# A change to a kernel

A Trainium2 kernel in raw Bass. Each change is traced through the code before it is run; then its result is given, and at the end why.

## The inputs

From the reference program:

~~~python
D_MODEL = 1024
BATCH = 1
SEQ = 512
DEPTH = 2
N_MIXERS = 2
N_HGRN_LAYERS = (DEPTH + 1) // 2
N_ATTN_LAYERS = DEPTH // 2
HGRN_EXPAND = 128
HGRN_HEADS = D_MODEL // HGRN_EXPAND
HGRN_KEY_DIM = HGRN_EXPAND
HGRN_VAL_DIM = D_MODEL // HGRN_HEADS
HGRN_QK_WIDTH = HGRN_HEADS * HGRN_KEY_DIM
HGRN_V_WIDTH = HGRN_HEADS * HGRN_VAL_DIM
HGRN_IN_WIDTH = 2 * HGRN_QK_WIDTH + 2 * HGRN_V_WIDTH
HGRN_CHUNK = 64
ATTN_HEAD_DIM = 128
DILATED_GROUPS = ((128, 1), (512, 4), (2048, 16))
HEADS_PER_GROUP = 4
N_GROUPS = len(DILATED_GROUPS)
ATTN_HEADS = HEADS_PER_GROUP * N_GROUPS
ATTN_WIDTH = ATTN_HEADS * ATTN_HEAD_DIM
ROPE_THETA = 10000.0
D_FF = ((8 * D_MODEL // 3 + 255) // 256) * 256
NORM_EPS = 1e-6
DEPTH_2 = 1
D_RNN = D_MODEL
RG_HEADS = 4
RG_BLOCK = D_RNN // RG_HEADS
RG_C = 8.0
CONV4_WIDTH = 4
D_CONV = D_MODEL
CONV3_WIDTH = 3
D_FF_2 = ((8 * D_MODEL + 3 * 256 - 1) // (3 * 256)) * 256
PLE_DIM = 256
EPS = 1e-6
W_IN = sum(IN_SPLITS)
_drawn_inputs = setup_inputs
def setup_inputs(seed=0):
    out = dict(first_inputs(seed))
    for name, value in second_inputs(seed + 1).items():
        if name != "x":
            out[name + "_2"] = value
    return out
def setup_inputs(seed=0):
    import zlib
    import numpy as np
    out = dict(_drawn_inputs(seed))
    spreads = {}
    factors = {'hgrn_out_norm': 3.08,
     'b_rg_r_2': 61.482,
     'b_rg_i_2': 32.893,
     'g_ple_2': 7.301,
     'norm_ffn': 3.586,
     'attn_w_qkv': 3.229,
     'attn_w_out': 3.226}
    for name, (base, spread) in spreads.items():
        noise = np.random.default_rng([zlib.crc32(name.encode()), seed]).standard_normal(out[name].shape)
        drawn = base * np.exp(spread * noise) if base else spread * noise
        out[name] = __import__('jax').numpy.asarray(drawn.astype(out[name].dtype))
    for name, factor in factors.items():
        out[name] = (out[name] * factor).astype(out[name].dtype)
    return out
~~~

## The kernel

This version passes the check below. Parts that the changes do not touch are left out, as marked.

~~~python
from contextlib import ExitStack
import numpy as np
import concourse.bass as bass
from concourse import mybir
F32 = mybir.dt.float32
F32R = mybir.dt.float32r
U8 = mybir.dt.uint8
ALU = mybir.AluOpType
ACT = mybir.ActivationFunctionType
AX_X = mybir.AxisListType.X
P = 128
S = 512
DM = 1024
KC = DM // P
DFF = 2816
FT = DFF // P
TT = S // P
HG = 8
AH = 12
GH = 4
PLE = 256
# ... lines 22 to 27 stand in the diff
MASKED = -1e30
RG_C = 8.0
V_NORM = 0
V_LB = V_NORM + 9 * KC
V_HG = V_LB + 3 * KC
V_C4W = V_HG + 1
V_C4B = V_C4W + 4 * KC
V_BR = V_C4B + KC
V_BI = V_BR + KC
V_LAM = V_BI + KC
V_C3W = V_LAM + KC
V_ALL = V_C3W + 3 * KC
def panel_plan():
    at, first = 0, {}
    for name, n in (("f", 4), ("q", 4), ("i", 4), ("g", 4), ("hgrn_out", 4),
                    ("up0", FT), ("down0", 12),
                    ("a0", 6), ("a1", 4), ("a2", 4), ("v1", 2), ("v2", 2), ("attn_out", 8),
                    ("up1", FT), ("down1", 12),
                    ("rx", 4), ("cx", 8), ("rg", 2), ("bg", 8), ("yg", 8), ("rg_out", 4),
                    ("up2", FT), ("down2", 12), ("ple", 1), ("gate", 4)):
        first[name] = at
        at += n
    first["end"] = at
    return first
def group_plan():
    at, first = 0, {}
    for name, n in (("f", 4), ("q", 4), ("i", 4), ("g", 4), ("hgrn_out", 4),
                    ("up0", FT), ("down0", 4),
                    ("a0", 6), ("a1", 4), ("a2", 4), ("v1", 2), ("v2", 2), ("attn_out", 4),
                    ("up1", FT), ("down1", 4),
                    ("rx", 4), ("cx", 8), ("rg", 8), ("bg", 8), ("yg", 8), ("rg_out", 4),
                    ("up2", FT), ("down2", 4), ("ple", 4), ("gate", 4)):
        first[name] = at
        at += n
    return first
SQ0 = [KC * m for m in range(5)] + [KC * (m + 1) for m in range(5, 8)]
GAIN = [V_NORM + KC * m for m in range(5)] + [V_NORM + KC * (m + 1) for m in range(5, 8)]
TWIN = 4
OUT_SPLIT = 6
PAN = panel_plan()
GRP = group_plan()
PAIRS = HG // 2
STEPS = len(LEVELS) + 1
def mixer_order():
    f, q, i, g = PAN["f"], PAN["q"], PAN["i"], PAN["g"]
    order = [f, q, i, i + 1, i + 2, i + 3]
    for k in range(1, PAIRS):
        order += [f + k, q + k, g + k - 1]
    return order + [g + PAIRS - 1]
MIX = mixer_order()
HOUT = len(MIX)
def at_f(p):
    return 6 + 3 * (p - 1) if p else 0
def at_q(p):
    return at_f(p) + 1
def at_g(p):
    return 8 + 3 * p if p < PAIRS - 1 else HOUT - 1
class Chain:
    def __init__(self, eng, sem):
        self.eng, self.sem, self.base, self.k, self.i, self.per = eng, sem, 0, 0, None, 0
    def now(self):
        return self.base + self.k if self.i is None else self.per * self.i + (self.base + self.k)
    def step(self, ins):
        ins.then_inc(self.sem, 1)
        self.k += 1
    def settle(self):
        self.eng.wait_ge(self.sem, self.now())
    def link(self, ins):
        self.step(ins)
        self.settle()
    def enter(self, i, per):
        self.base += self.k
        self.k, self.i, self.per = 0, i, per
    def leave(self, n):
        assert self.k == self.per, f"{self.k} steps in the body, {self.per} stated"
        self.base += self.per * n
        self.k, self.i = 0, None
FIRST_CUTS = (0, 2, 4, KC)
FAC_LO = 32
def build(nc, wall, x_t, p_t, vecs_d, ident_d, cs_d, lmask_d, amask_d, sel_d, out_t):
    with ExitStack() as ctx:
        UNIT = 4 * S
        def sb(name, shape, dt=F32):
            return ctx.enter_context(nc.sbuf_tensor(name, shape, dt))
        def sem(name):
            return ctx.enter_context(nc.semaphore(name))
# ... lines 114 to 126 left out
        ones = sb("ones", [P, P])
        ident = sb("ident", [P, P])
# ... lines 129 to 132 left out
        lmask = sb("lmask", [P, len(LEVELS) + 1, P], U8)
# ... lines 134 to 156 left out
        key = [place(f"key{e}", "a", 20 + 2 * e, [P, 2 * S]) for e in range(2)]
# ... lines 158 to 160 left out
        scores_of_pair = [place(f"score_pair{e}", "a", 40 + 2 * e, [P, 2 * S]) for e in range(2)]
        scores = [scores_of_pair[n // 2][:, (n % 2) * S:(n % 2 + 1) * S] for n in range(4)]
        lmask_f = place("lmask_f", "a", 41, [P, len(LEVELS) + 1, P])
# ... lines 164 to 192 left out
        PB = [ctx.enter_context(nc.psum_tensor(f"bank{i}", [P, S], F32)) for i in range(8)]
        MS = PB[4]
        def pair(g):
            return PB[2 * (g % 2)], PB[2 * (g % 2) + 1]
        def token_bank(n_th, t):
            return PB[6 + t] if n_th == 0 and t < 2 else PB[4 + t] if n_th == 2 and t >= 2 else PB[t]
# ... lines 199 to 213 left out
        masks_ready = sem("masks_ready")
# ... lines 215 to 247 left out
        lev_free = sem("lev_free")
# ... lines 249 to 318 left out
        def vec_i(first, i, step, s):
            return vecs[:, bass.ds(i * step + (first + s), 1)]
        def span_of(l):
            return 1 << (l - 1)
        def decay_at(p, l):
# ... lines 324 to 326 left out
            at = 2 * S - 4 * S // m
            return decay[p % 2][:, at:at + 2 * S // m]
        def halves_of(t, l):
            m = span_of(l)
            b = t.rearrange("p (n c) -> p n c", c=2 * m)
            return b[:, :, 0:m], b[:, :, m:2 * m]
# ... lines 333 to 335 left out
        def level_mask(l):
            m = span_of(l)
            t = lmask[:, LEVELS.index(m), :].rearrange("p (a n c) -> p a n c", a=1, c=2 * m)[:, :, :, m:2 * m]
            return t.to_broadcast([P, 2 * TT, P // (2 * m), m])
        def level_bank(l):
            return PB[5 + l % 2]
        def ends_of(p, l):
            t = decay_at(p, l).rearrange("p (n two) -> p n two", two=2)
            to = [P, S // span_of(l), span_of(l)]
            return t[:, :, 0:1].to_broadcast(to), t[:, :, 1:2].to_broadcast(to)
        def tail_bank(hd):
            return PB[5] if hd == HG - 1 else PB[7]
        def root_bank(hd):
            return PB[6] if hd == HG - 1 else MS
        def key_bank(hd):
            return PB[hd - 1] if hd >= HG - 2 else tail_bank(hd)
# ... lines 352 to 359 left out
        def score_bank(hd):
            return PB[5] if hd < GH else PB[5 + hd % 2]
        def turn_bank(hd):
            return PB[7] if hd < GH or hd % 2 == 0 else MS
        def weigh_bank(hd):
            return PB[7] if hd < GH else PB[(4, 5, 6, 7, 2, 3, 2, 3)[hd - GH]]
        def factor_bank(hd):
            return PB[(5, 6, 7, 4)[hd % 4]]
# ... lines 368 to 371 left out
        def row_bank(g):
            t = PB[5 + g][0:GH, :]
# ... lines 374 to 382 left out
        def rg_banks(q):
            return [PB[n] for n in ((4, 5), (6, 7), (0, 1), (2, 3))[q]]
        def tokens(t):
            return slice(t * S // 2, (t + 1) * S // 2)
        def part_bank(t, c):
            return PB[5 + c] if t else pair(GRP["gate"] + 3)[c]
        def sum_bank(t):
            return PB[7] if t else MS
        def ple_banks(q):
            return (PB[5], PB[6]) if q == 2 else pair(GRP["ple"] + q)
        def rx_banks(t):
            return [PB[n] for n in ((0, 1), (2, 3), (6, 7), (4, 5))[t]]
        block = ctx.enter_context(nc.Block())
        @block.sync
        def _(sp):
# ... lines 398 to 421 left out
            sp.dma_start(ident[:], ident_d).then_inc(const_loaded, 16)
# ... lines 423 to 437 left out
            for p in range(PAN["ple"], PAN["end"]):
                at = PAN["end"] - 1 if p == PAN["ple"] else p - 1
                sp.wait_ge(lo_ready, p - 1)
                sp.dma_start(raw[:, p % 2, :], wall[at]).then_inc(raw_loaded[p % 2], 16)
# ... lines 442 to 451 left out
        def _(pool):
            def lo(p, s, i=None):
                q = p if i is None else i * 2 + p
                pool.wait_ge(hi_ready, q + 1)
                for k in range(PANEL // S):
                    c = slice(k * S, (k + 1) * S)
# ... lines 458 to 467 left out
            def lo_piece(p, a, b):
# ... lines 469 to 471 left out
                for k in range(a, b):
                    c = slice(k * S, (k + 1) * S)
# ... lines 474 to 485 left out
            def fold_keys(p, l):
# ... lines 487 to 489 left out
                low = halves_of(key[p % 2], l)[0]
                nc.gpsimd.tensor_tensor(low, low, ends_of(p, l)[1], ALU.mult).then_inc(kend_ready, 1)
            nc.gpsimd.memset(ones[:], 1.0).then_inc(consts_ready, 1)
            nc.gpsimd.memset(sel[:], 0.0).then_inc(consts_ready, 1)
            for k in range(4):
                if k < 3:
                    pool.wait_ge(first_hi, k + 1)
                c = slice(k * S, (k + 1) * S)
# ... lines 498 to 536 left out
        def _(act):
# ... lines 538 to 540 left out
            def conv(p, i=None, step=2):
# ... lines 542 to 546 left out
                else:
                    act.wait_ge(raw_loaded[s], i * (8 * step) + 16 * (p // 2 + s))
                    act.wait_ge(panel_done, i * step + (p - 1))
# ... lines 550 to 571 left out
            def norm_scale(m):
# ... lines 573 to 580 left out
                ch.step(af(rstd[:], MS[:], ACT.Ln, bias=eps[:, 0:1], scale=1.0 / DM))
                if m == 0:
                    ch.step(af(rcol[:, 0:TT], PB[5][:, 0:TT], ACT.Ln, bias=eps[:, 0:1], scale=1.0 / DM))
                ch.settle()
# ... lines 585 to 587 left out
            def column_scale():
                act.wait_ge(columns_done, 1)
                for n, bank in enumerate((PB[5], MS)):
                    af(rcol[:, n * TT:(n + 1) * TT], bank[:].rearrange("p (k c) -> p k c", c=P)[:, :, 0], ACT.Copy)\
# ... lines 592 to 619 left out
            ch.link(af(eps[:], ones[:, 0:1], ACT.Copy, scale=EPS))
# ... lines 621 to 678 left out
            def root_log(hd):
# ... lines 680 to 682 left out
                ch.step(af(root_of(hd)[:], root_bank(hd)[:], ACT.Ln, bias=eps[:, 0:1], scale=1.0 / P))
            def root_exp(hd):
                ch.settle()
# ... lines 686 to 689 left out
            def tail(hd, step):
                if step == 0:
                    keys_by_token(hd)
                elif step == 2:
                    head_squares(hd)
                elif step == 3:
# ... lines 696 to 739 left out
            def halves(g, t):
                for c in range(2):
                    bank = pair(GRP[f"a{g}"] + t)[c]
                    act.wait_ge(qk_ready, 4 * g + t)
                    af(rot[0:64, c, :], bank[64:128, :], ACT.Copy)
                    af(rot[64:128, c, :], bank[0:64, :], ACT.Copy).then_inc(rot_ready, 1)
# ... lines 746 to 957 left out
        def _(dve):
# ... lines 959 to 1005 left out
                        ch.link(cp(act_hi[:, i * 2 + s, :], un[:, s, :]))
                        tt(act_lo[:, i * 2 + s, :], un[:, s, :], act_hi[:, i * 2 + s, :].bitcast(F32),
                           ALU.subtract).then_inc(act_ready, 1)
                ch.leave(FT // 2)
                if f == 2:
                    dve.wait_ge(p_loaded, 16)
                    ch.link(cp(p_hi[:], un[:]))
                    tt(p_lo[:], un[:], p_hi[:].bitcast(F32), ALU.subtract).then_inc(pf_ready, 1)
                residual(PAN[f"down{f}"], GRP[f"down{f}"], 3, r, m + 1)
            dve.wait_ge(vecs_loaded, 16)
            for j in range(KC):
                lower(0, j)
            row = [vecs[:, V_LB + KC * k:V_LB + KC * (k + 1)] for k in range(3)]
            lam = vecs[:, V_LAM:V_LAM + KC]
            ch.link(tt(lb[:, 3, :], row[0], row[1], ALU.max))
            ch.link(tt(lb[:, 3, :], lb[:, 3, :], row[2], ALU.max))
            for k in range(3):
                ins = tt(lb[:, k, :], row[k], lb[:, 3, :], ALU.subtract)
            ins.then_inc(lb_in, 1)
            ch.link(ts(spl[:, 2, :], lam, -1.0, None, ALU.mult))
            ch.link(ts(spl[:, 0, :], spl[:, 2, :], 0.0, None, ALU.max))
            tt(spl[:, 1, :], lam, spl[:, 2, :], ALU.min).then_inc(lb_in, 1)
            for j in range(KC):
                sums(0, j)
            twin = vecs[:, GAIN[TWIN] + KC:GAIN[TWIN] + 2 * KC]
            tt(twin, vecs[:, GAIN[TWIN]:GAIN[TWIN] + KC], twin, ALU.mult).then_inc(gains_joined, 1)
            dve.wait_ge(lb_exp, 1)
            ch.link(tt(lb[:, 3, :], lb[:, 0, :], lb[:, 1, :], ALU.add))
            ch.link(tt(lb[:, 3, :], lb[:, 3, :], lb[:, 2, :], ALU.add))
            ch.link(nc.vector.reciprocal(lb[:, 4, :], lb[:, 3, :]))
            ch.link(tt(lb[:, 0, :], lb[:, 0, :], lb[:, 4, :], ALU.mult))
            ch.link(ts(lb[:, 1, :], lb[:, 0, :], -1.0, 1.0, ALU.mult, ALU.add))
            dve.wait_ge(rstd_ready, 1)
            def both_scaled(n, t, ready, before):
                for c in range(2):
                    ins = tt(t[:, c * S:(c + 1) * S], pair(n)[c][:], rstd[:], ALU.mult)
                ins.then_inc(ready, 1)
                dve.wait_ge(ready, before + 1)
                dve.sem_inc(group_free, 1)
            def forget_in(p):
                dve.wait_ge(panel_done, at_f(p) + 1)
                if p:
                    dve.wait_ge(kend_ready, (STEPS - 1) * (p - 1) + 1)
                    dve.wait_ge(decay_made, (STEPS - 1) * (p - 1) + 1)
                both_scaled(at_f(p), forget, fin_ready, p)
            def forgets(p):
                dve.wait_ge(fsig_ready, p + 1)
                for a in range(2):
                    t = forget[:, a * S:(a + 1) * S]
                    ins = ts(t, t, lb[:, 1, 2 * p + a:2 * p + a + 1], lb[:, 0, 2 * p + a:2 * p + a + 1], ALU.mult, ALU.add)
                ins.then_inc(forget_ready, 1)
            def keys(p):
                dve.wait_ge(forget_ready, p + 1)
                if p > 1:
                    dve.wait_ge(ket_done, 2 * p - 2)
                ts(key[p % 2][:], forget[:], -1.0, 1.0, ALU.mult, ALU.add).then_inc(key_ready, 1)
            def query_in(p):
                dve.wait_ge(panel_done, at_q(p) + 1)
                if p:
                    dve.wait_ge(lev_done, 2 * STEPS * (p - 1) + 2)
                both_scaled(at_q(p), query, qin_ready, p)
            def first_decay(p):
                dve.wait_ge(query_ready, p + 1)
                if p > 1:
                    dve.wait_ge(o_done, 2 * p - 2)
                tt(q_dec[p % 2][:], query[:], forget[:], ALU.mult).then_inc(qdec_ready, 1)
            def fold_queries(p, l):
                dve.wait_ge(lev_done, 2 * STEPS * p + 2 * l + 2)
                dve.wait_ge(qdec_ready, STEPS * p + l)
                if l > 1:
                    dve.wait_ge(decay_made, (STEPS - 1) * p + l - 1)
                high = halves_of(q_dec[p % 2], l)[1]
                tt(high, high, ends_of(p, l)[0], ALU.mult).then_inc(qdec_ready, 1)
            def gate_in(p):
                n = at_g(p)
                dve.wait_ge(panel_done, n + 1)
                both_scaled(n, gate[:, 2 * p % 4:2 * p % 4 + 2, :].rearrange("p c s -> p (c s)"), gin_ready, p)
            def take_products(p, a):
                n = 2 * STEPS * p + a
# ... lines 1085 to 1092 stand in the diff
                dve.wait_ge(lev_free, n)
                bank = level_bank(l)[:].rearrange("p (a n c) -> p a n c", a=2 * TT, c=span_of(l))
                nc.vector.copy_predicated(later_half(scores_of_pair[p % 2][:], l), level_mask(l), bank)\
                    .then_inc(lev_free, 2)
            def chunk_states(hd):
                bank, to = tail_bank(hd), states_of(hd)
                ends = decay_at(hd // 2, STEPS)[:, (hd % 2) * TT:(hd % 2 + 1) * TT]
                dve.wait_ge(kv_done, hd + 1)
                dve.wait_ge(decay_made, (STEPS - 1) * (hd // 2 + 1))
                if hd:
                    dve.wait_ge(o_done, hd if hd < HG - 1 else hd - 1)
                ch.link(cp(to[:, 0, :], bank[:, 0:P]))
                for c in range(1, 3):
                    ins = stt(to[:, c, :], to[:, c - 1, :], ends[:, c:c + 1], bank[:, c * P:(c + 1) * P],
                              ALU.mult, ALU.add)
                    if c == 1:
                        ch.link(ins)
                ins.then_inc(states_ready, 1)
            def head_scaled(hd):
                dve.wait_ge(orstd_ready, hd + 1)
                stt(root_bank(hd)[:], tail_bank(hd)[:], vec(V_HG, 0), root_of(hd)[:], ALU.mult, ALU.mult)\
                    .then_inc(on_ready, 1)
            def head_gated(hd):
                dve.wait_ge(on_ready, hd + 1)
                dve.wait_ge(gate_ready, hd // 2 + 1)
                out = root_bank(hd)[:]
                ch.link(tt(out, out, gate[:, hd % 4, :], ALU.mult))
                ch.link(cp(o_hi[:, hd, :], out))
                tt(o_lo[:, hd, :], out, o_hi[:, hd, :].bitcast(F32), ALU.subtract).then_inc(oh_ready, 1)
            def tail(hd, step):
                if step == 1:
                    chunk_states(hd)
                elif step == 3:
                    head_scaled(hd)
            forget_in(0)
            query_in(0)
            forgets(0)
            keys(0)
            first_decay(0)
            dve.wait_ge(lam_exp, 1)
            ch.link(ts(spl[:, 2, :], spl[:, 1, :], 2.0, None, ALU.add))
            ch.link(nc.vector.reciprocal(spl[:, 3, :], spl[:, 2, :]))
            ch.link(tt(spl[:, 1, :], spl[:, 1, :], spl[:, 3, :], ALU.mult))
            ch.link(tt(spl[:, 2, :], spl[:, 1, :], spl[:, 1, :], ALU.mult))
            ch.link(ts(spl[:, 3, :], spl[:, 2, :], 1.0 / 19, 1.0 / 17, ALU.mult, ALU.add))
            for k in (15, 13, 11, 9, 7, 5, 3, 1):
                ch.link(tt(spl[:, 3, :], spl[:, 3, :], spl[:, 2, :], ALU.mult))
                ch.link(ts(spl[:, 3, :], spl[:, 3, :], 1.0 / k, None, ALU.add))
            ch.link(tt(spl[:, 3, :], spl[:, 3, :], spl[:, 1, :], ALU.mult))
            ch.link(stt(spl[:, 0, :], spl[:, 3, :], 2.0, spl[:, 0, :], ALU.mult, ALU.add))
            ch.link(ts(spl[:, 0, :], spl[:, 0, :], RG_C, None, ALU.mult))
            ts(spl[:, 4, :], spl[:, 0, :], -1.0, None, ALU.mult)
# ... lines 1145 to 1152 stand in the diff
                        take_products(p, 0)
                        take_products(p, 1)
                    else:
                        fold_queries(p, l)
                        take_level(p, l)
                    if p and l == (1 if p < PAIRS - 1 else 2):
                        gate_in(p - 1)
                    if l == 4 and p:
                        head_gated(2 * p - 2)
                    if l == 0 and p > 1:
                        head_gated(2 * p - 3)
                    if p < PAIRS - 1:
                        if l == 2:
                            forget_in(p + 1)
                        elif l == 3:
                            forgets(p + 1)
                        elif l == 5:
                            keys(p + 1)
                            query_in(p + 1)
                        elif l == 7:
                            first_decay(p + 1)
                    if p:
                        tail(2 * p - 2 + l // 4, l % 4)
            head_gated(HG - 3)
            chunk_states(HG - 2)
            chunk_states(HG - 1)
            gate_in(PAIRS - 1)
            for hd in (HG - 2, HG - 1):
                head_scaled(hd)
                head_gated(hd)
            residual(PAN["hgrn_out"], GRP["hgrn_out"], 1, 0, 1)
            ffn(0, 1, 1)
            def rotate(g, t):
                grp = GRP[f"a{g}"] + t
                for c in range(2):
                    j = (t // 2) * AH + GH * g + 2 * (t % 2) + c
                    dve.wait_ge(rot_ready, 2 * (4 * g + t) + c + 1)
                    bank = pair(grp)[c][:]
                    ch.step(tt(bank, bank, cs[:, 0, :], ALU.mult))
                    ch.link(tt(rot[:, c, :], rot[:, c, :], cs[:, 1, :], ALU.mult))
                    if g:
                        ins = tt(by_residue(aqk[:, j, :]), in_order(bank), in_order(rot[:, c, :]), ALU.add)
                    else:
                        ins = tt(aqk[:, j, :], bank, rot[:, c, :], ALU.add)
                ins.then_inc(qk_ready, 1)
                dve.wait_ge(qk_ready, 4 * g + t + 1)
                dve.sem_inc(group_free, 1)
            def spread(k, n=TT):
                return amask[:, k:k + 1, :].to_broadcast([P, n, P])
            def maxima(hd):
                r = 4 * (hd % 2)
                s_h = scores_of(hd)
                dve.wait_ge(s_done, hd + 1)
                bank = score_bank(hd)[:].rearrange("p (n c) -> p n c", c=P)
                ch.step(tt(s_h[:], bank, spread(0 if hd < 2 * GH else 2), ALU.add))
                if hd < GH:
                    prev = PB[6][:, P:S].rearrange("p (n c) -> p n c", c=P)
                    ch.step(tt(s_ab[1][:, 1:TT, :], prev, spread(1, TT - 1), ALU.add))
                ch.settle()
                ch.step(nc.vector.tensor_reduce(mst[:, hd, :], s_h[:], AX_X, ALU.max))
                if hd < GH:
                    ch.link(nc.vector.tensor_reduce(cols[:, r + 3, 1:TT], s_ab[1][:, 1:TT, :], AX_X, ALU.max))
                    ch.step(tt(mst[:, hd, 1:TT], mst[:, hd, 1:TT], cols[:, r + 3, 1:TT], ALU.max))
                ch.settle()
                ts(cols[:, r + 1, :], mst[:, hd, :], -ATT_SCALE, None, ALU.mult).then_inc(max_ready, 1)
            def head_sums(hd):
                r = 4 * (hd % 2)
                dve.wait_ge(p_ready, hd + 1)
                if hd < GH:
                    ch.step(tt(lst[:, hd, 1:TT], lst[:, hd, 1:TT], cols[:, r + 3, 1:TT], ALU.add))
            def attended(hd):
                dve.wait_ge(pv_done, hd + 1)
                cp(o_raw[:, hd, :], weigh_bank(hd)[:]).then_inc(oraw_ready, 1)
            dve.wait_ge(cs_loaded, 16)
            dve.wait_ge(rstd_ready, 3)
            for a in range(2):
                ins = tt(cs[:, a, :], cs[:, a, :], rstd[:], ALU.mult)
            ch.link(ins)
            for t in range(4):
# ... lines 1232 to 1250 left out
            ch.link(cp(trow[:], PB[5][0:GH, :]))
# ... lines 1252 to 1258 left out
            ch.settle()
# ... lines 1260 to 1274 left out
            def weighted(hd):
                dve.wait_ge(fac_done, hd + 1)
                dve.wait_ge(oraw_ready, hd + 1)
                bank = factor_bank(hd)[:]
                tt(bank, o_raw[:, hd, :], bank, ALU.mult).then_inc(prod_ready, 1)
# ... lines 1280 to 1291 left out
            tt(sq[:, 0, :], sq[:, 0, :], PB[5][:], ALU.mult).then_inc(t5_ready, 1)
# ... lines 1293 to 1300 left out
            def rx_taps(t):
                dve.wait_ge(rx_scaled, 2 * t + 2)
                dve.wait_ge(rx_tapped, 2 * t + 2)
                for tap in range(3):
                    d = 3 - tap
                    for c in range(2):
# ... lines 1307 to 1311 left out
                        else:
                            ch.step(ins)
                    if tap < 2:
                        ch.settle()
# ... lines 1316 to 1329 left out
            for j in range(KC):
# ... lines 1331 to 1333 left out
                ch.step(tt(sq[:, s, :], pair(g)[1][:], ssq2[:], ALU.mult))
                stt(h[:, j, :], h[:, j, :], vec(GAIN[TWIN], j), rstd2[:], ALU.mult, ALU.mult).then_inc(h_ready, 1)
                ch.settle()
# ... lines 1337 to 1346 left out
            def scan(k):
# ... lines 1348 to 1350 left out
                ch.step(nc.vector.tensor_tensor_scan(rr[:, k, :], rr[:, k, :], x4[:, k, :], 0.0, ALU.mult, ALU.add))
            for j in range(KC):
# ... lines 1353 to 1363 left out
                ch.step(stt(cc[:, j, :], un[:, s, :], 1.0, cc[:, j, :], ALU.add, ALU.mult))
# ... lines 1365 to 1392 left out
            for q in range(3):
# ... lines 1394 to 1401 left out
                for j in (2 * q, 2 * q + 1):
                    gated(j, j, slice(0, S))
                for j in (2 * q, 2 * q + 1):
# ... lines 1405 to 1411 left out
                    last_gain(j, j, slice(0, S))
# ... lines 1413 to 1441 left out
        def _(pe):
            def mm(out, lhsT, rhs, start=True, stop=True):
                return nc.tensor.matmul(out, lhsT, rhs, start=start, stop=stop, skip_group_check=True)
            def at(c, i, step):
                return c if i is None else i * step + c
            def panel(p, g, x_hi, x_lo, i=None, pstep=2, gstep=2, ks=tuple(range(KC)), first=True, last=True,
# ... lines 1448 to 1451 left out
                pe.wait_ge(hi_ready, at(p + 1, i, pstep))
                if first:
                    pe.wait_ge(group_free, at(g + 1, i, gstep))
                if late:
                    ks, last_k, last = ks[:-1], ks[-1], False
                for n, k in enumerate(ks):
# ... lines 1458 to 1463 left out
                    for c in range(2):
                        mm(banks[c][:], w[0][:, n, c * P:(c + 1) * P], x_hi[:, k, :], first and n == 0, False)
                        mm(banks[c][:], w[0][:, n, c * P:(c + 1) * P], x_lo[:, k, :], False, False)
# ... lines 1467 to 1470 left out
                pe.wait_ge(lo_ready, at(p + 1, i, pstep))
                for c in range(2):
                    for n, k in enumerate(ks):
                        ins = mm(banks[c][:], w[1][:, n, c * P:(c + 1) * P], x_hi[:, k, :], False,
                                 last and n == nk - 1)
                if late:
                    pe.wait_ge(inputs[0], inputs[1] + last_k + 1)
                    for c in range(2):
                        for a, (v, x) in enumerate(((w[0], x_hi), (w[0], x_lo), (w[1], x_hi))):
                            ins = mm(banks[c][:], v[:, nk - 1, c * P:(c + 1) * P], x[:, last_k, :], False, a == 2)
                ins.then_inc(panel_done, 1)
            def first_panel():
                w = [t[:, 0, :].rearrange("p (k c) -> p k c", c=HALF) for t in (w_hi, w_lo)]
                pe.wait_ge(group_free, 1)
                for k in range(KC):
# ... lines 1486 to 1490 left out
                    for c in range(2):
                        for a, (v, x) in enumerate(((w[0], u_hi), (w[0], u_lo), (w[1], u_hi))):
                            ins = mm(pair(0)[c][:], v[:, k, c * P:(c + 1) * P], x[:, k, :], k == 0 and a == 0,
# ... lines 1494 to 1508 left out
            def residual(name, x_hi, x_lo, cuts, inputs, late=False):
                per = len(cuts) - 1
                with pe.Fori(0, 2) as i:
                    for s in range(2):
                        for t in range(per):
                            panel(PAN[name] + per * s + t, GRP[name] + s, x_hi, x_lo, i, 2 * per, 2,
                                  tuple(range(cuts[t], cuts[t + 1])), t == 0, t == per - 1,
                                  inputs if s == 0 else None, late=late and s == 0)
            def by_tokens(p0, g, n_th, tile_of, beside=None):
                for s in range(2):
                    p = p0 + s
                    w = [t[:, p % 2, :].rearrange("p (k c) -> p k c", c=S) for t in (w_hi, w_lo)]
                    pe.wait_ge(hi_ready, p + 1)
                    pe.wait_ge(lo_ready, p + 1)
                    for t in range(TT):
                        if s == 0 and t % 2 == 0 and (n_th or t) and (n_th, t) != (2, 2):
                            pe.wait_ge(group_free, g + t // 2 + 1)
                        for n in range(4):
                            k = 4 * s + n
                            for a, (x, v) in enumerate(((u_hi, w[0]), (u_lo, w[0]), (u_hi, w[1]))):
                                ins = mm(token_bank(n_th, t)[:], tile_of(x[:, k, :], t), v[:, n, :], k == 0 and a == 0,
                                         k == KC - 1 and a == 2)
                        if t == TT - 1:
                            ins.then_inc(panel_done, 1)
                        elif s:
                            ins.then_inc(tok_done, 1)
                        if beside:
                            beside(s, t)
            def norm(m):
                pe.wait_ge(sum_added, SQ0[m] + (2 * KC if m == TWIN else KC))
                ins = mm(MS[:], ones[:], ssq[:])
                if m == TWIN:
                    ins = mm(PB[5][:], ones[:], ssq2[:])
                if m == 0:
                    for t in range(TT):
                        ins = mm(PB[5][:, t:t + 1], near(ssq, t), ones[:, 0:1])
                ins.then_inc(ms_ready, 1)
            def token_columns():
                pe.wait_ge(rstd_ready, 3)
                for k in range(2 * TT):
                    bank, tile_of = ((PB[5], near), (MS, far))[k // TT]
                    ins = nc.tensor.transpose(near(bank, k % TT), tile_of(rstd, k % TT), ident[:])
                ins.then_inc(columns_done, 1)
            def last_sum(t):
                pe.wait_ge(sum_added, SQ0[7] + 6)
                mm(sum_bank(t)[:, tokens(t)], ones[:], ssq[:, tokens(t)], True, False)
                for c in range(2):
                    pe.wait_ge(sq_ready, SQ0[7] + 6 + 2 * t + c + 1)
                    ins = mm(sum_bank(t)[:, tokens(t)], ones[:], sq8[:, 6 + c, tokens(t)], False, c == 1)
                ins.then_inc(ms_ready, 1)
            def last_gates(p, g):
                w = [t[:, p % 2, :].rearrange("p (k c) -> p k c", c=HALF) for t in (w_hi, w_lo)]
                def part(t, c, k, v, x, first, last):
                    return mm(part_bank(t, c)[:, tokens(t)], v[:, k, c * P:(c + 1) * P], x[:, k, tokens(t)], first, last)
                pe.wait_ge(hi_ready, p + 1)
                pe.wait_ge(group_free, g + 1)
                for c in range(2):
                    for k in range(KC):
                        part(0, c, k, w[0], u_hi, k == 0, False)
                        part(0, c, k, w[0], u_lo, False, False)
                pe.wait_ge(lo_ready, p + 1)
                for c in range(2):
                    for k in range(KC):
                        ins = part(0, c, k, w[1], u_hi, False, k == KC - 1)
                    ins.then_inc(last_part, 1)
                for c in range(2):
                    for k in range(KC):
                        part(1, c, k, w[0], u_hi, k == 0, False)
                        part(1, c, k, w[0], u_lo, False, False)
                        ins = part(1, c, k, w[1], u_hi, False, k == KC - 1)
                    ins.then_inc(last_part, 1)
                    if c == 0:
                        last_sum(0)
            def near(t, n):
                return t[:, n * P:(n + 1) * P]
            def far(t, n):
                return t[:, n::TT]
            def ffn(f, m):
                project(f"up{f}", FT, u_hi, u_lo, m)
# ... lines 1588 to 1595 stand in the diff
                by_tokens(2 + 2 * t, 2 + 2 * t, t, near)
            def k_step(n, k, x_hi, x_lo):
                w = [t[:, n % 2, :].rearrange("p (k c) -> p k c", c=HALF) for t in (w_hi, w_lo)]
                if k == 0:
                    pe.wait_ge(lo_ready, n + 1)
                    pe.wait_ge(group_free, n + 1)
                for c in range(2):
                    for a, (v, x) in enumerate(((w[0], x_hi), (w[0], x_lo), (w[1], x_hi))):
                        ins = mm(pair(n)[c][:], v[:, k, c * P:(c + 1) * P], x[:, k, :], k == 0 and a == 0,
                                 k == KC - 1 and a == 2)
                if k == KC - 1:
                    ins.then_inc(panel_done, 1)
            def out_step(n, k):
                pe.wait_ge(oh_ready, k + 1)
                k_step(n, k, o_hi, o_lo)
            def early_late(bank, k, q, m, b, col):
                early, late = slice(2 * m * b, 2 * m * b + m), slice(2 * m * b + m, 2 * m * (b + 1))
                return mm(bank[early, col + m * b:col + m * (b + 1)], k[:, early], q[:, late])
            def level(p, l, a):
                n = 2 * STEPS * p + 2 * l + a
                q = query if l == 0 else q_dec[p % 2]
                if a == 0 and l == 0:
                    pe.wait_ge(query_ready, p + 1)
                    pe.wait_ge(key_ready, p + 1)
                elif a == 0:
                    pe.wait_ge(qdec_ready, STEPS * p + l)
                    if l > 1:
                        pe.wait_ge(kend_ready, (STEPS - 1) * p + l - 1)
                if a == 0:
                    if l == 0 and p or l == 1:
                        pe.wait_ge(lev_free, 2 * STEPS * p + 2 * l)
                    elif l > 2:
# ... lines 1628 to 1641 stand in the diff
                if hd >= HG - 2:
                    pe.wait_ge(lev_free, 2 * STEPS * PAIRS - 2 * (HG - 1 - hd))
                elif hd:
                    pe.wait_ge(on_ready, hd)
                for c in range(TT - 1):
                    ins = nc.tensor.transpose(near(key_bank(hd), c), near(key[hd // 2 % 2], TT * (hd % 2) + c), ident[:])
                ins.then_inc(ket_done, 1)
            def chunk_states(hd):
                pe.wait_ge(ket_ready, hd + 1)
                if hd == HG - 2:
                    pe.wait_ge(on_ready, hd)
                for c in range(TT - 1):
                    ins = mm(near(tail_bank(hd), c), keys_turned(hd)[:, c, :], near(val[:, c, :], hd))
                ins.then_inc(kv_done, 1)
            def outputs(hd):
                pe.wait_ge(states_ready, hd + 1)
                pe.wait_ge(qdec_ready, STEPS * (hd // 2 + 1))
                pe.wait_ge(lev_free, 2 * STEPS * (hd // 2 + 1))
                bank = tail_bank(hd)
                for c in range(TT):
                    ins = mm(near(bank, c), near(val[:, c, :], hd), near(scores[hd % 4], c), True, c == 0)
                    if c:
                        ins = mm(near(bank, c), states_of(hd)[:, c - 1, :], near(q_dec[hd // 2 % 2], TT * (hd % 2) + c),
                                 False, True)
                ins.then_inc(o_done, 1)
            def mean_squares(hd):
                pe.wait_ge(osq_ready, hd + 1)
                if 0 < hd < HG - 1:
                    pe.wait_ge(oh_ready, hd)
                mm(root_bank(hd)[:], ones[:], sq[:, hd % 2, :]).then_inc(oms_done, 1)
            def tail(hd, step):
                if step == 0:
                    keys_by_token(hd)
                elif step == 1:
                    chunk_states(hd)
                elif step == 2:
                    outputs(hd)
                else:
                    mean_squares(hd)
            pe.wait_ge(const_loaded, 80)
            for p in range(PAIRS):
                for l in range(STEPS):
                    level(p, l, 0)
                    level(p, l, 1)
                    if p:
                        tail(2 * p - 2 + l // 4, l % 4)
                    if p < PAIRS - 1:
                        for k in range(3 * l, 3 * l + 3):
                            k_step(6 + 3 * p + k // KC, k % KC, u_hi, u_lo)
                    else:
                        k_step(HOUT - 1, l, u_hi, u_lo)
            keys_by_token(HG - 2)
            out_step(HOUT, 0)
            keys_by_token(HG - 1)
            for k in (1, 2):
                out_step(HOUT, k)
            chunk_states(HG - 2)
            chunk_states(HG - 1)
            out_step(HOUT, 3)
            outputs(HG - 2)
            out_step(HOUT, 4)
            outputs(HG - 1)
            out_step(HOUT, 5)
            mean_squares(HG - 2)
            mean_squares(HG - 1)
            for k in range(6):
                out_step(HOUT + 1, k)
            for n in range(HOUT, HOUT + 2):
                for k in range(6, KC):
                    out_step(n, k)
            panel(HOUT + 2, HOUT + 2, o_hi, o_lo)
            panel(HOUT + 3, HOUT + 3, o_hi, o_lo)
            ffn(0, 1)
            def score(hd):
                pe.wait_ge(qk_ready, 4 * (hd // GH + 1))
                if hd == 0:
                    pe.wait_ge(v_ready, 1)
                if hd:
                    pe.wait_ge(max_ready, hd if hd <= GH else hd - 1)
                q, k = aqk[:, hd, :], aqk[:, AH + hd, :]
                for n in range(TT):
                    ins = mm(near(score_bank(hd), n), near(q, n), near(k, n))
                    if hd < GH and n:
                        ins = mm(near(PB[6], n), near(q, n), near(k, n - 1))
                ins.then_inc(s_done, 1)
            def turn(hd):
# ... lines 1728 to 1732 left out
                for n in range(TT):
                    ins = nc.tensor.transpose(near(turn_bank(hd), n), scores_of(hd)[:, n, :], ident[:])
                    if hd < GH and n:
                        ins = nc.tensor.transpose(near(MS, n), s_ab[1][:, n, :], ident[:])
                ins.then_inc(pt_done, 1)
            def weigh(hd):
                g, c = hd // GH, (hd % GH) * P
                bank = weigh_bank(hd)
                pe.wait_ge(v_ready, g + 1)
                pe.wait_ge(pt_ready, hd + 1)
                for n in range(TT):
                    ins = mm(near(bank, n), av[:, g, n, c:c + P], turned_scores(hd)[:, n, :], True, g > 0 or n == 0)
                    if g == 0 and n:
                        ins = mm(near(bank, n), av[:, g, n - 1, c:c + P], pt_b[:, n, :], False, True)
                ins.then_inc(pv_done, 1)
            def rows(src, done):
                for g in range(3):
                    for n in range(TT):
                        ins = nc.tensor.transpose(PB[5 + g][0:GH, n * P:(n + 1) * P],
                                                  src[:, GH * g:GH * (g + 1), n], ident[:])
                ins.then_inc(done, 1)
            def factor(hd):
# ... lines 1755 to 1759 left out
                mm(factor_bank(hd)[:], sel_r[:, hd % GH, :], fac[:, hd // GH, :]).then_inc(fac_done, 1)
# ... lines 1761 to 1765 left out
            by_tokens(PAN["a0"] + 4, GRP["a0"] + 4, 2, near)
# ... lines 1767 to 1847 left out
            for s in range(2):
# ... lines 1849 to 1851 left out
                for q in range(4):
# ... lines 1853 to 1855 left out
                    for c in range(2):
                        for n in range(2):
                            k = 2 * q + n
                            for a, (v, x) in enumerate(((w[0], x4_hi), (w[0], x4_lo), (w[1], x4_hi))):
                                ins = mm(rg_banks(q)[c][:], v[:, k, c * P:(c + 1) * P], x[:, k, :],
# ... lines 1861 to 1870 left out
            for q in range(4):
                if q != 2:
                    pe.wait_ge(group_free, GRP["ple"] + q + 1)
                for c in range(2):
                    j = 2 * q + c
                    for k in range(2):
                        for a, (v, x) in enumerate(((w[0], p_hi), (w[0], p_lo), (w[1], p_hi))):
                            ins = mm(ple_banks(q)[c][:], v[:, k, j * P:(j + 1) * P], x[:, k, :],
# ... lines 1879 to 1886 left out
            for _ in range(9):
                mm(part_bank(0, 0)[:, 0:P], ones[:], ones[:])
# ... lines 1889 to 1934 left out
def _constants():
# ... lines 1936 to 1940 left out
    lm = [(a // (2 * m) == b // (2 * m)) & (a % (2 * m) < m) & (b % (2 * m) >= m) for m in LEVELS]
    lmask = np.stack([*lm, a == b], axis=1).astype(np.float32)
# ... lines 1943 to 1947 left out
    return np.eye(P, dtype=np.float32), cs.astype(np.float32), lmask, amask.astype(np.float32), sel
def kernel(**inputs):
# ... lines 1950 to 1952 left out
    ident, cs, lmask, amask, sel = _constants()
    arrays = {
        "wall": _panels(i), "x_t": np.ascontiguousarray(i["x"][0].T), "p_t": np.ascontiguousarray(i["p_2"][0, 0].T),
        "vecs_in": np.ascontiguousarray(_vecs(i)), "ident_in": ident, "cs_in": cs, "lmask_in": lmask,
# ... lines 1957 to 1965 left out
~~~

## The check

Each version is built for the chip and then run in the instruction-level simulator with its race detector on. The run must end, and the outputs must be finite and agree with the reference within bounds. A version can fail by a data race, a semaphore race, a deadlock, NaN or inf, wrong values, a read of memory that it has not written, or a refusal by the build. The simulator fills memory that was never written with NaN and refuses most reads of bytes that still belong to an earlier tile.

## Change 1, to the kernel above

~~~diff
--- before.py
+++ after.py
@@ -22,6 +22,7 @@
 PANEL = 2048
 HALF = PANEL // KC
 LEAST_BLOCK = 16
+CUT = 32
 LEVELS = (64, 32, 16, 8, 4, 2, 1)
 EPS = 1e-6
 ATT_SCALE = 128 ** -0.5
@@ -1085,8 +1086,8 @@
                 dve.wait_ge(lev_done, n + 1)
                 bank = PB[5 + a][:].rearrange("p (n c) -> p n c", c=P)
                 s3 = scores[(2 * p + a) % 4][:].rearrange("p (n c) -> p n c", c=P)
-                tt(s3, bank, ident[:].rearrange("p (n c) -> p n c", n=1).to_broadcast([P, TT, P]), ALU.mult)\
-                    .then_inc(lev_free, 1)
+                own = lmask[:, len(LEVELS):len(LEVELS) + 1, :].to_broadcast([P, TT, P])
+                nc.vector.copy_predicated(s3, own, bank).then_inc(lev_free, 1)
             def take_level(p, l):
                 n = 2 * STEPS * p + 2 * l
                 dve.wait_ge(lev_done, n + 2)
@@ -1145,8 +1146,12 @@
             ts(spl[:, 5, :], spl[:, 0, :], -2.0, None, ALU.mult)
             dve.wait_ge(const_loaded, 80)
             cp(lmask[:], lmask_f[:]).then_inc(masks_ready, 1)
+            dve.wait_ge(masks_ready, 1)
+            for e in range(2):
+                ins = nc.vector.memset(scores_of_pair[e][:], 0.0)
+            ch.step(ins)
             cp(sel_r[:], sel[:]).then_inc(sel_ready, 1)
-            dve.wait_ge(masks_ready, 1)
+            ch.settle()
             for p in range(PAIRS):
                 for l in range(STEPS):
                     if l == 0:
@@ -1588,8 +1593,8 @@
                 residual(f"down{f}", act_hi, act_lo, (0, 8, 16, FT), (act_ready, FT * f))
             pe.sem_inc(group_free, 2)
             pe.wait_ge(consts_ready, 1)
-            for _ in range(17):
-                ins = mm(PB[7][:, 0:P], ones[:], ones[:])
+            for n in range(17):
+                ins = mm(near(PB[5], n % TT), ones[:], ones[:])
             first_panel()
             panel(1, 1, u_hi, u_lo, m=0, norm_at=KC)
             for t in range(2):
@@ -1628,14 +1633,18 @@
                         pe.wait_ge(lev_free, 2 * STEPS * p + 2 * l - 2)
                 for c in range(TT * a, TT * a + TT):
                     if l == 0:
-                        ins = mm(near(PB[5 + a], c - TT * a), near(key[p % 2], c), near(q, c))
+                        for b in range(P // CUT):
+                            at = slice(CUT * b, CUT * (b + 1))
+                            ins = mm(near(PB[5 + a], c - TT * a)[at, at], near(key[p % 2], c)[:, at], near(q, c)[:, at])
                     elif span_of(l) >= LEAST_BLOCK:
                         for b in range(P // (2 * span_of(l))):
                             ins = early_late(near(level_bank(l), c // 2), near(key[p % 2], c), near(q, c),
                                              span_of(l), b, (c % 2) * P // 2)
                     else:
-                        ins = mm(level_bank(l)[:, c * P // 2:(c + 1) * P // 2], near(key[p % 2], c),
-                                 halves_of(near(q, c), l)[1])
+                        for b in range(P // CUT):
+                            at, to = slice(CUT * b, CUT * (b + 1)), c * P // 2 + b * CUT // 2
+                            ins = mm(level_bank(l)[at, to:to + CUT // 2], near(key[p % 2], c)[:, at],
+                                     halves_of(near(q, c)[:, at], l)[1])
                 ins.then_inc(lev_done, 1)
             def keys_by_token(hd):
                 pe.wait_ge(kend_ready, (STEPS - 1) * (hd // 2 + 1))
~~~

### Trace

1. The hunks, in order.
- H1 adds `CUT = 32`.
- H2, `take_products`: the multiply by `ident` becomes `copy_predicated(s3, own, bank)` with `lmask` slot 7. It reads PB[5+a], writes `scores`, and still adds 1 to `lev_free`.
- H3, VectorE: the `masks_ready` wait moves up. Two memsets zero `scores_of_pair[0..1]`, followed by `ch.step` and `ch.settle()`.
- H4, TensorE warm-up: 17 matmuls move from `PB[7][:, 0:P]` to `near(PB[5], n % TT)`.
- H5, `level`: l = 0 and the spans below 16 become four 32-partition matmuls per chunk, into PB[5], PB[6].

2. H2, the mask and operands. `LEVELS` has 7 entries, so `own` is slot 7 of `lmask` [P, 8, P] U8. `np.stack([*lm, a == b], axis=1)` puts the identity in that slot. It is written by `cp(lmask[:], lmask_f[:])`, and `dve.wait_ge(masks_ready, 1)` stands before the loop. There is one PSUM input (`bank`), the mask and `s3` are in SBUF, and all start at partition 0. The shapes are [128, 4, 128] throughout. The operands are legal.

3. H2, what is no longer written. The old multiply wrote all of `s3`, with zeros off the diagonal. The new copy writes only the diagonal. `take_level` writes only where `a // (2m) == b // (2m)`, `a % 2m < m` and `b % 2m >= m`, which over m = 64..1 covers every a < b. Entries with a > b must be zero when `outputs` reads `near(scores[hd % 4], c)`.
- p = 0 uses scores 0 and 1 (pair 0), and p = 1 uses scores 2 and 3 (pair 1). Both are zeroed by H3.
- p = 2 and p = 3 reuse these buffers. The diagonal and all a < b are rewritten, and a > b is never selected, so it keeps the memset's 0.

The values hold provided nothing else lands in units 40 to 43 meanwhile; the other `place` lines are left out.

4. H3, the memsets and `lmask_f`. `score_pair0` starts at unit 40 with [P, 2S] fp32, which is 4096 bytes, 2 units of `UNIT = 4 * S` = 2048. It covers units 40 and 41, and `score_pair1` covers 42 and 43. `lmask_f` at 41 is 8 × 128 × 4 = 4096 bytes, units 41 and 42. Do the memsets overwrite the float mask before the copy has read it? `cp(lmask[:], lmask_f[:]).then_inc(masks_ready, 1)` increments on completion, and `dve.wait_ge(masks_ready, 1)` now precedes both memsets. The load of `lmask_f` is covered by `dve.wait_ge(const_loaded, 80)`. The overwrite comes after the last printed read.

5. H3, memset before the first predicated copy. Only the second memset carries `ch.step(ins)`, and `ch.settle()` waits for it before `take_products(0, 0)` writes pair 0. The Trainium skill, "PSUM — Partial Sum Buffer", states that the VectorE queue is strict FIFO and that engine-attached increments fire on completion. The second memset's completion is therefore taken to cover the first. The chain count rises by one outside any `enter`/`leave` body, so `assert self.k == self.per` is untouched. `cp(sel_r[:], sel[:])` between them touches neither buffer.

6. H3, an earlier tenant of units 40 to 43. The first write to pair 0 used to sit behind `lev_done` ≥ 1, and to pair 1 behind `lev_done` ≥ 17. It now comes right after `first_decay(0)`. Among printed placements only `lmask_f` overlaps. The remaining placements are left out, so another tenant cannot be tested.

7. H4. n = 0..16 gives n % 4 = 0, 1, 2, 3, 0, ..., 0, so all 512 columns of PB[5] are written on 128 partitions, each with `start=True`. The later users are `norm(0)` (`PB[5][:, t:t + 1]`) on the same engine, then ScalarE's `Ln` of `PB[5][:, 0:TT]` after the sum. Matmuls complete in program order, and these use the same full row tile. `ones` is covered by `pe.wait_ge(consts_ready, 1)`.

8. H4 removes the only early write of PB[7]. Is PB[7] read before it is written? Its first users are `keys_by_token(0)`, with transposes into columns 0:384, then `chunk_states`, with matmuls into the same columns read as `bank[:, c * P:(c + 1) * P]` for c ≤ 2. `outputs` fills all four chunks before `head_scaled` reads the whole bank. Each printed read follows a write.

9. H5, l = 0. For c = 0, b = 0..3 the output is partitions 32b:32b+32 × columns 32b:32b+32 of the chunk. `lhsT` is `near(key, c)[:, at]` (K = 128, M = 32), and `rhs` is the same 32 query tokens. The output start partitions are 0, 32, 64 and 96. The Trainium skill, "TensorE: Matmul & The Clock Gate", gives 0/32/64/96 as the tile positions, with the column tile set by the output's start partition. All four are column tiles of row tile 0 on disjoint quadrants, so there is no bank conflict. Every matmul has `start=True`, so it overwrites; clearing the bits leaves the neighbours' data. The diagonal lies inside these blocks.

10. Does `take_products` read unwritten PSUM? It reads the whole bank, but only the diagonal blocks are now written at l = 0.
- PB[5], p = 0: filled completely by H4.
- PB[6], p = 0: `by_tokens(2, 2, 0, near)` uses `token_bank(0, 0)` = PB[6], `[:]`, all 128 × 512, before `level(0, 0, 1)`.

Both banks are fully written before the first read. The stale values off the diagonal are not selected by the mask.

11. H5, small spans. `span_of(l)` is 1, 2, 4, 8 for l = 1..4, and these take the cut branch; l = 5..7 (16, 32, 64) stay with `early_late`. `to = c * 64 + 16 b`, so c = 0, b = 0 gives columns 0:16, c = 3, b = 2 gives 224:240, and c = 7, b = 3 gives 496:512, which is inside the bank. `halves_of` of a 32-column slice has 32/(2m) blocks of m, which is 16 columns, matching `CUT // 2`.
- In the old layout, column j of a chunk's 64 is block j // m, query token 2m(j // m) + m + j % m.
- Columns 16b:16b+16 are therefore the late tokens of 32b:32b+32, which is the same layout.
- The mask selects keys in the same 2m block, and 2m ≤ 16 divides 32, so every selected key partition lies in `at`. For m = 8, b = 1, tokens 40..47 pair with keys 32..39, partitions 32:64.

12. Semaphores. `ins.then_inc(lev_done, 1)` stays on the last matmul, and in-order completion covers the others. `lev_done` still gains 2 per level and `lev_free` 1 + 1 at l = 0 and 2 per level after. No TensorE wait was removed, and the removed `ident` read drops no wait. H1 adds no storage.

13. Weighing. No fault follows from the printed lines. The riskiest new accesses are the memsets over `lmask_f`, closed by `dve.wait_ge(masks_ready, 1)`, and the whole-bank read of PB[5], closed by the moved warm-up. The residual risks are an unseen tenant of units 40 to 43, the first memset being ordered only through the second's increment, and the builder's handling of an output at partition 96. The version is expected to pass.

Verdict before the run: it passes the check (chance of passing: 77 in 100).

### Result

The version passed the check. It also gave the right result on a Trainium2 chip.

## Why change 1 passed

A near version read memory that it had not written, or went out of bounds:

~~~text
RuntimeError: Attempt to read data for psum tensor bank5 (id: 6) accessed memory that's partially uninitialized
~~~

From that version to this one:

~~~diff
--- before.py
+++ after.py
@@ -1594,6 +1594,6 @@
             pe.sem_inc(group_free, 2)
             pe.wait_ge(consts_ready, 1)
-            for _ in range(17):
-                ins = mm(PB[7][:, 0:P], ones[:], ones[:])
+            for n in range(17):
+                ins = mm(near(PB[5], n % TT), ones[:], ones[:])
             first_panel()
             panel(1, 1, u_hi, u_lo, m=0, norm_at=KC)
~~~

The easiest break is the whole-bank read in `take_products`: `bank = PB[5 + a][:]`, passed to `copy_predicated(s3, own, bank)`. At l = 0 the cut matmuls write only `[at, at]` blocks, 4 chunks × 4 blocks × 32 × 32 = 16384 of 65536 elements, a quarter of the bank. Before the change the full 128 × 128 matmuls filled the bank themselves.

The rule comes from the message: the simulator refuses most reads of a partially written operand, here evidently also where the mask selects nothing. PB[6] is safe because `token_bank(0, 0)` is PB[6] and `by_tokens` writes it whole. Before that read PB[5] has no such writer among the printed lines of the near version; `norm(0)` writes only columns 0:4. The warm-up `mm(near(PB[5], n % TT), ones[:], ones[:])` closes the gap: n % 4 covers all 512 columns on 128 partitions.

The near version kept the warm-up on `PB[7][:, 0:P]`, and its message names `bank5` as partially uninitialized. The reader is not named; it is likely `take_products(0, 0)`. The identity mask selects only diagonal elements, all freshly written, so that version would likely be harmless on a chip (not run).

The trace in hindsight. Steps 7 and 10 decided it: the whole-bank read of PB[5] follows the moved warm-up.

Step 8 is false in "the only early write of PB[7]" and "Its first users are `keys_by_token(0)`": `token_bank(0, 1)` is PB[7], so `by_tokens` writes all 512 columns earlier. Its conclusion stands.

Step 6 is also wrong in "right after `first_decay(0)`": the `spl` chain behind `lam_exp`, the wait on `const_loaded`, the copy into `lmask` and the wait on `masks_ready` stand between. Steps 3 and 6 rested on left-out `place` lines. Step 5 took completion order from a statement about queue order.

The pass shows that the build accepts an output at partition 96, that no other tenant of units 40 to 43 spoiled the values, and that the race detector accepted the single `ch.step` after both memsets.

To carry over. When a matmul is cut to write only part of a PSUM bank that a masked copy still reads whole, find the earlier instruction that wrote the rest of each such bank before its first read; the mask did not exempt the unselected elements from the simulator's check here.
